# A change to a kernel

A Trainium2 kernel in Tile. Each change is traced through the code before it is run; then its result is given, and at the end why.

## The inputs

From the reference program:

~~~python
D_MODEL = 1024
BATCH = 1
SEQ = 256
DEPTH = 1
HEAD_DIM = 64
MOBA_HEADS = 8
MOBA_BLOCK = 256
MOBA_TOPK = 3
MOBA_Q_CHUNK = 8
DSA_HEADS = 8
DSA_TOPK = 256
DSA_Q_CHUNK = 16
IDX_HEADS = 8
IDX_DIM = 64
MEM_LEN = 256
X_HEADS = 4
X_HEAD_DIM = 128
ROPE_THETA = 10000.0
RMS_EPS = 1e-6
N_BRANCH = 3
MOBA_W = MOBA_HEADS * HEAD_DIM
DSA_W = DSA_HEADS * HEAD_DIM
X_W = X_HEADS * X_HEAD_DIM
IN_SIZES = (MOBA_W, MOBA_W, MOBA_W, MOBA_W, DSA_W, DSA_W, DSA_W, DSA_W,
            IDX_HEADS * IDX_DIM, IDX_DIM, IDX_HEADS, X_W, X_W, N_BRANCH * D_MODEL)
IN_WIDTH = 4 * MOBA_W + 4 * DSA_W + IDX_HEADS * IDX_DIM + IDX_DIM + IDX_HEADS + 2 * X_W + N_BRANCH * D_MODEL
kernel_name = 'hybrid_moba_dsa_xattn_gated_block'
NEG_INF = -jnp.inf
_drawn_inputs = setup_inputs
def setup_inputs(seed: int = 0) -> dict:
    key = jax.random.key(seed)
    ks = jax.random.split(key, 12)
    f32 = jnp.float32
    nrm = lambda k, shape, s: jax.random.normal(k, shape, f32) * s
    return {
        'x': nrm(ks[0], (BATCH, SEQ, D_MODEL), 1.0),
        'mem': nrm(ks[1], (BATCH, MEM_LEN, D_MODEL), 1.0),
        'g_in': 1.0 + nrm(ks[2], (DEPTH, D_MODEL), 0.02),
        'w_in': nrm(ks[3], (DEPTH, D_MODEL, IN_WIDTH), D_MODEL ** -0.5),
        'b_merge': nrm(ks[4], (DEPTH, N_BRANCH * D_MODEL), 0.1),
        'g_mem': 1.0 + nrm(ks[5], (DEPTH, D_MODEL), 0.02),
        'w_mem_kv': nrm(ks[6], (DEPTH, D_MODEL, 2 * X_W), D_MODEL ** -0.5),
        'w_up_moba': nrm(ks[7], (DEPTH, MOBA_W, D_MODEL), MOBA_W ** -0.5),
        'w_up_dsa': nrm(ks[8], (DEPTH, DSA_W, D_MODEL), DSA_W ** -0.5),
        'w_up_cross': nrm(ks[9], (DEPTH, X_W, D_MODEL), X_W ** -0.5),
        'w_out': nrm(ks[10], (DEPTH, D_MODEL, D_MODEL), D_MODEL ** -0.5),
        'g_final': 1.0 + nrm(ks[11], (D_MODEL,), 0.02),
    }
def setup_inputs(seed=0):
    import zlib
    import numpy as np
    out = dict(_drawn_inputs(seed))
    spreads = {}
    factors = {'g_in': 5.924, 'b_merge': 8.0, 'g_mem': 8.0, 'g_final': 2.828}
    for name, (base, spread) in spreads.items():
        noise = np.random.default_rng([zlib.crc32(name.encode()), seed]).standard_normal(out[name].shape)
        drawn = base * np.exp(spread * noise) if base else spread * noise
        out[name] = __import__('jax').numpy.asarray(drawn.astype(out[name].dtype))
    for name, factor in factors.items():
        out[name] = (out[name] * factor).astype(out[name].dtype)
    return out
~~~

## The kernel

This version passes the check below.

~~~python
from collections import defaultdict
from contextlib import ExitStack
import concourse.bass as bass
import concourse.tile as tile
from concourse import mybir
from concourse._compat import with_exitstack
F32 = mybir.dt.float32
F32R = mybir.dt.float32r
AF = mybir.ActivationFunctionType
OP = mybir.AluOpType
AX = mybir.AxisListType
P = 128
S = 256
D = 1024
NK = D // P
NH = 8
HD = 64
XH = 4
TOPK = 64
EPS = 1e-6
NEG = -1e30
TAKEN = -3e38
IN_BLOCKS = [
    ("i0", [(4096, 256), (4672, 8)]),
    ("i1", [(4352, 256), (4608, 64)]),
    ("mq", [(0, 512)]),
    ("mk0", [(512, 256)]),
    ("mk1", [(768, 256)]),
    ("mv", [(1024, 512)]),
    ("dq0", [(2048, 256)]),
    ("dq1", [(2304, 256)]),
    ("dk0", [(2560, 256)]),
    ("dk1", [(2816, 256)]),
    ("dv", [(3072, 512)]),
    ("xq0", [(4680, 256)]),
    ("xq1", [(4936, 256)]),
    ("mg0", [(1536, 256)]),
    ("mg1", [(1792, 256)]),
    ("dg0", [(3584, 256)]),
    ("dg1", [(3840, 256)]),
    ("xg0", [(5192, 256)]),
    ("xg1", [(5448, 256)]),
] + [(f"l{b}{c}", [(5704 + 1024 * b + 256 * c, 256)]) for b in range(3) for c in range(4)]
IN_BLOCKS = [
    (name + suffix, part)
    for name, parts in IN_BLOCKS
    for suffix, part in (
        (("", [(parts[0][0], P)]), ("+", [(parts[0][0] + P, P)]))
        if sum(c for _, c in parts) == 2 * P else (("", parts),)
    )
]
SPLIT_AHEAD = 3
LOAD_AHEAD = 6
WRAW = 4
WARM = 9
HALVED = 2
ORDER = (
    "mk0", "mk1", "dv", "i0", "i1", "xq0", "xq1", "dq0", "dq1", "dk0", "dk1", "xk0", "xk1",
    "xv", "dg0", "mg0", "mg1", "dg1", "xg0", "xg1", "l00", "l10", "u00", "l20", "u10", "u20",
    "l01", "u01", "l21", "l11", "u11", "u21", "l02", "u02", "l03", "l12", "l22", "l23", "u03",
    "u12", "l13", "u13", "u22", "u23",
)
LOAD_ROWS = 2.5
X_STATS = 7
IDX = (27, 28.5, 37)
TURNS = (('mq', 8.5, 14), ('mk', 13, 17), ('dq', 32.5, 35.5), ('dk', 38.5, 41.5))
M_PAIRS = ((20, 23.5), (23, 26), (25.5, 27.5), (27.5, 29.5))
D_PAIRS = ((45.5, 47.5), (47.5, 49), (49.5, 51.5), (53.5, 56))
X_HEADS = (43.5, 46, 48.5, 51)
GATES = 58
MEM = (7, 10.5, 13, 15.5, 23)
def block_places(blocks, nk):
    places, at = {}, 0
    for name, parts in blocks:
        n = sum(c for _, c in parts)
        places[name] = (at, n)
        at += P * nk * n
    return places
class Steps:
    def __init__(self):
        self.steps = []
        self.side = defaultdict(list)
        self.first = {}
        self.end = {}
    def add(self, load, mm):
        self.steps.append((load, mm))
    def at(self, step, fn, *args):
        self.side[step].append((fn, args))
@with_exitstack
def hybrid_layer_kernel(
    ctx: ExitStack,
    tc: tile.TileContext,
    x: bass.AP,
    xT: bass.AP,
    memT: bass.AP,
    x0g: bass.AP,
    w_in: bass.AP,
    w_kv: bass.AP,
    w_up: bass.AP,
    w_out: bass.AP,
    g_final: bass.AP,
    consts: bass.AP,
    out: bass.AP,
):
    nc = tc.nc
    const = ctx.enter_context(tc.tile_pool(name="const", bufs=1))
    raws = ctx.enter_context(tc.tile_pool(name="raws", bufs=4))
    ws = ctx.enter_context(tc.tile_pool(name="ws", bufs=SPLIT_AHEAD + 2))
    work = ctx.enter_context(tc.tile_pool(name="work", bufs=2))
    keep = ctx.enter_context(tc.tile_pool(name="keep", bufs=1))
    psum = ctx.enter_context(tc.tile_pool(name="psum", bufs=1, space=bass.MemoryType.PSUM))
    ctx.enter_context(tc.manual_schedule(engines={mybir.EngineType.PE, mybir.EngineType.Pool}))
    in_places = block_places(IN_BLOCKS, NK)
    plan = Steps()
    at = plan.at
    def k4(nm, dt=F32):
        return keep.tile([P, 4, S], dt, name=nm, tag="t4", bufs=6)
    def v4(nm):
        return keep.tile([P, 4, S], F32, name=nm, tag="v4", bufs=2)
    cst = const.tile([P, 512], F32, name="cst")
    x_first = const.tile([P, S + 2 * NK + 24], F32, name="x_first")
    ones = const.tile([P, P], F32, name="ones")
    eps_t = const.tile([P, 1], F32, name="eps_t")
    tab = const.tile([P, 2, P], F32, name="tab")
    tabT = const.tile([P, 2, S], F32, name="tabT")
    bias_c = const.tile([P, 3 * P], F32, name="bias_c")
    iw = const.tile([P, 2, NH], F32, name="iw")
    rB = const.tile([P, S], F32, name="rB")
    mB = const.tile([P, S], F32, name="mB")
    xs_rstd = const.tile([P, 2], F32, name="xs_rstd")
    ident_r = const.tile([P, P], F32R, name="ident_r")
    x_rstd = const.tile([P, 2], F32, name="x_rstd")
    m_rstd = const.tile([P, 2], F32, name="m_rstd")
    tab0 = cst[:, 0:256].rearrange("p (t c) -> p t c", t=2)
    ident = cst[:, 256:384]
    causal = cst[:, 384:512]
    acts = {}
    def load_act(src_t, gcol, nm, pair):
        if pair == 0:
            acts[nm, "raw"] = raws.tile([P, NK, S], F32, name=f"{nm}T", tag="xr", bufs=1)
            acts[nm] = [
                keep.tile([P, NK, S], F32R, name=f"{nm}{p}", tag=f"{nm}{p}") for p in ("hi", "lo")
            ]
        hi, lo = acts[nm]
        raw = acts[nm, "raw"][:, 2 * pair : 2 * pair + 2, :]
        if nm == "x" and pair == 0:
            nc.sync.dma_start(x_first, x0g)
            load_weights(0, 0)
            nc.sync.dma_start(raw[:, 1, :], src_t[:, 1, :])
            load_weights(0, 1)
        else:
            nc.sync.dma_start(raw, src_t[:, 2 * pair : 2 * pair + 2, :])
        return lambda: split_act(raw, hi, lo, gcol, pair, nm)
    def split_act(raw, hi, lo, gcol, pair, nm):
        for j in range(2):
            k = 2 * pair + j
            g = x_first[:, S + gcol + k : S + gcol + k + 1]
            src = x_first[:, 0:S] if nm == "x" and k == 0 else raw[:, j, :]
            nc.scalar.activation(hi[:, k, :], src, AF.Copy, scale=g)
            nc.vector.scalar_tensor_tensor(
                lo[:, k, :], src, g, hi[:, k, :].bitcast(F32),
                op0=OP.mult, op1=OP.subtract,
            )
        if nm == "e":
            square_sum(raw, nm, pair)
    def square_sum(raw, nm, pair):
        sq = work.tile([P, 2, S], F32, name=f"{nm}sq{pair}", tag=("esq" if pair == 0 else "gate"),
                       bufs=(1 if pair == 0 else 3))
        nc.scalar.activation(sq, raw, AF.Square)
        if pair == 0:
            acts[nm, "sq"] = sq
        else:
            nc.vector.tensor_tensor(acts[nm, "sq"], acts[nm, "sq"], sq, op=OP.add)
    def row_sums(nm):
        ps = psum.tile([P, 512], F32, name=f"{nm}ss", tag="tp", bufs=1)
        for t in range(2):
            for j in range(2):
                nc.tensor.matmul(
                    ps[:, t : t + 1], acts[nm, "sq"][:, j, t * P : (t + 1) * P], ones[:, 0:1],
                    start=j == 0, stop=j == 1,
                )
        return ps[:, 0:2]
    def rsqrt(r, ss, nm):
        v, sd, e = (work.tile([P, 2], F32, name=f"{nm}n{i}", tag=f"n{i}") for i in range(3))
        nc.vector.tensor_scalar(v, ss, 1.0 / D, EPS, op0=OP.mult, op1=OP.add)
        nc.scalar.activation(sd, v, AF.Sqrt)
        nc.vector.reciprocal(r, sd)
        nc.vector.tensor_tensor(e, r, r, op=OP.mult)
        nc.vector.tensor_tensor(e, e, v, op=OP.mult)
        nc.vector.tensor_scalar(e, e, -0.5, 1.5, op0=OP.mult, op1=OP.add)
        nc.vector.tensor_tensor(r, r, e, op=OP.mult)
    loaded, halves = {}, {}
    def load_weights(s, j=None):
        src, off, nk_all, n, k0, nk = plan.steps[s][0]
        if not j:
            loaded[s] = raws.tile([P, nk, n], F32, name=f"w{s}r", tag="wraw", bufs=WRAW)
        a, b = (0, nk) if j is None else (j, j + 1)
        v = bass.AP(
            tensor=src.tensor, offset=src.offset + off + (k0 + a) * n,
            ap=[[nk_all * n, P], [1, (b - a) * n]],
        )
        nc.sync.dma_start(loaded[s][:, a:b, :].rearrange("p k n -> p (k n)"), v)
    def split_weights(s):
        raw = loaded.pop(s)
        shape = list(raw.shape)
        hi = ws.tile(shape, F32R, name=f"w{s}h", tag="whi")
        lo = ws.tile(shape, F32R, name=f"w{s}l", tag="wlo")
        part = 1 if s < HALVED else shape[1]
        for j in range(0, shape[1], part):
            ks = slice(j, j + part)
            nc.scalar.copy(hi[:, ks, :], raw[:, ks, :])
            nc.vector.tensor_sub(lo[:, ks, :], raw[:, ks, :], hi[:, ks, :].bitcast(F32))
        halves[s] = (hi, lo)
    def product(ps, a, b, first, last):
        (ah, al), (bh, bl) = a, b
        nc.tensor.matmul(ps, ah, bh, start=first, stop=False)
        nc.tensor.matmul(ps, ah, bl, start=False, stop=False)
        nc.tensor.matmul(ps, al, bh, start=False, stop=last)
    accs = {}
    def acc_bank(nm):
        tag, bufs = {"mq1": ("sc", 2), "mk0": ("y", 1)}.get(nm[0:3], ("mm", 4))
        return psum.tile([P, 512], F32, name=f"{nm}ps", tag=tag, bufs=bufs)
    def acc_tiles(nm):
        accs[nm] = [acc_bank(f"{nm}_{t}") for t in range(2)]
    def gemm(nm, act, src, place, nk=NK):
        off, n = place
        plan.first[nm] = len(plan.steps)
        for k0 in range(0, nk, 2):
            def mm(w, half, k0=k0):
                if k0 + half == 0:
                    acc_tiles(nm)
                a = act()
                for kk in (half,):
                    k = k0 + kk
                    for t in range(2):
                        tok = slice(t * P, (t + 1) * P)
                        product(
                            accs[nm][t][:, :n], (a[0](k, tok), a[1](k, tok)),
                            (w[0][:, kk, :], w[1][:, kk, :]), k == 0, k == nk - 1,
                        )
            plan.add((src, off, nk, n, k0, 2), mm)
        plan.end[nm] = len(plan.steps)
    def products_t(ps, w, act, ks, nk, cols):
        a = act()
        for kk, k in enumerate(ks):
            product(
                ps, (w[0][:, kk, cols], w[1][:, kk, cols]),
                (a[0](k, slice(0, S)), a[1](k, slice(0, S))), k == 0, k == nk - 1,
            )
    def gemm_t(nm, act, src, off):
        plan.first[nm] = len(plan.steps)
        for f in range(2):
            def mm(w, half, f=f):
                if f + half == 0:
                    accs[nm] = acc_bank(nm).rearrange("p (f s) -> p f s", f=2)
                products_t(
                    accs[nm][:, f, :], [p[:, 4 * half : 4 * half + 4, :] for p in w],
                    act, range(4 * half, 4 * half + 4), NK, slice(0, P),
                )
            plan.add((src, off + f * P * NK * P, NK, P, 0, NK), mm)
        plan.end[nm] = len(plan.steps)
    def gemm_u(nm, act, src, off):
        plan.first[nm] = len(plan.steps)
        def mm(w, half):
            if half == 0:
                accs[nm] = acc_bank(nm).rearrange("p (f s) -> p f s", f=2)
            products_t(accs[nm][:, half, :], w, act, range(4), 4, slice(half * P, half * P + P))
        plan.add((src, off, 4, 2 * P, 0, 4), mm)
        plan.end[nm] = len(plan.steps)
    def gemm_kv(nm, off):
        for k0 in range(0, NK, 4):
            def mm(w, half, k0=k0):
                if k0 + half == 0:
                    accs[nm] = [acc_bank(f"{nm}_{f}")[:, 0:S] for f in range(2)]
                for f in range(2):
                    products_t(
                        accs[nm][f], [p[:, 2 * half : 2 * half + 2, :] for p in w], act_m,
                        range(k0 + 2 * half, k0 + 2 * half + 2), NK, slice(f * P, f * P + P),
                    )
            plan.add((w_kv, off, NK, 2 * P, k0, 4), mm)
        plan.end[nm] = len(plan.steps)
    def gemm_k(nm, act, src, place):
        off, n = place
        for k0 in range(0, NK, 2):
            def mm(w, half, k0=k0):
                if k0 + half == 0:
                    for hf in range(2):
                        accs[f"{nm}{hf}"] = [acc_bank(f"{nm}{hf}_{f}")[:, 0:S] for f in range(2)]
                for f in range(4):
                    products_t(
                        accs[f"{nm}{f // 2}"][f % 2], [p[:, half : half + 1, :] for p in w],
                        act, (k0 + half,), NK, slice(f * P, f * P + P),
                    )
            plan.add((src, off, NK, n, k0, 2), mm)
    def blocks_of(pair):
        return [lambda k, c, p=p: p[:, k, c] for p in pair]
    def act_x():
        return blocks_of(acts["x"])
    def act_m():
        return blocks_of(acts["e"])
    gated_y, u_split = {}, {}
    gemm("mv", act_x, w_in, in_places["mv"])
    gemm_k("mq", act_x, w_in, in_places["mq"])
    plan.steps = [plan.steps[4 * b + r] for r in range(4) for b in range(2)]
    plan.end.update({"mv": 7, "mq": 8, "mq0": 8, "mq1": 8})
    for nm in ORDER:
        if nm in ("i0", "i1", "dv"):
            gemm(nm, act_x, w_in, in_places[nm])
        elif nm == "xv":
            gemm(nm, act_m, w_kv, (P * NK * 512, 512))
        elif nm[0:2] == "xk":
            gemm_kv(nm, P * NK * 256 * int(nm[2]))
        elif nm[0] == "u":
            b, c = int(nm[1]), int(nm[2])
            gemm_u(nm, lambda b=b: blocks_of(gated_y[b]), w_up, (4 * b + c) * P * 4 * 256)
        else:
            gemm_t(nm, act_x, w_in, in_places[nm][0])
    end = plan.end
    def rope(z, nh, t, r, nm):
        w = nh * HD
        t1 = work.tile([P, 512], F32, name=f"{nm}t1", tag="t1")
        t2 = work.tile([P, 512], F32, name=f"{nm}t2", tag="t2")
        c = tab[:, t, 0:HD].unsqueeze(1).to_broadcast([P, nh, HD])
        s = tab[:, t, HD : 2 * HD].rearrange("p (a d) -> p a d", a=2)
        s = s.unsqueeze(1).to_broadcast([P, nh, 2, HD // 2])
        z3 = z.rearrange("p (h d) -> p h d", h=nh)
        sw = bass.AP(
            tensor=z.tensor, offset=z.offset + HD // 2,
            ap=[list(z.ap[0]), [HD, nh], [-(HD // 2), 2], [1, HD // 2]],
        )
        nc.vector.tensor_tensor(t1[:, :w].rearrange("p (h d) -> p h d", h=nh), z3, c, op=OP.mult)
        nc.vector.tensor_tensor(
            t2[:, :w].rearrange("p (h a d) -> p h a d", h=nh, a=2), sw, s, op=OP.mult
        )
        nc.vector.tensor_tensor(r, t1[:, :w], t2[:, :w], op=OP.add)
    def nat_tile(nm):
        return work.tile([P, 512], F32, name=nm, tag="nat", bufs=3)
    idx = {}
    def idx_evac0():
        for t in range(2):
            idx["nat", t] = nat_tile(f"iq{t}")
            z = accs["i0"][t]
            rope(z[:, 0:256], 4, t, idx["nat", t][:, 0:256], f"i0{t}")
            nc.vector.tensor_scalar(
                iw[:, t, :], z[:, 256:264], x_rstd[:, t : t + 1], float(NH**-0.5),
                op0=OP.mult, op1=OP.mult,
            )
    def idx_evac1():
        for t in range(2):
            z = accs["i1"][t]
            rope(z[:, 0:256], 4, t, idx["nat", t][:, 256:512], f"i1{t}")
            ik = work.tile([P, HD], F32, name=f"ik{t}", tag="ik")
            rope(z[:, 256:320], 1, t, ik, f"ik{t}")
            qs = idx["qs", t] = k4(f"iqs{t}", F32R).rearrange("p a b -> p (a b)").rearrange(
                "p (h d) -> p h d", h=NH
            )
            ks = work.tile([P, 2, P], F32R, name=f"iks{t}", tag="iks")
            q3 = idx["nat", t].rearrange("p (h d) -> p h d", h=NH)
            nc.scalar.copy(qs[:, :, 0:HD], q3)
            nc.vector.tensor_sub(qs[:, :, HD:P], q3, qs[:, :, 0:HD].bitcast(F32))
            nc.scalar.copy(ks[:, 0, 0:HD], ik)
            nc.vector.tensor_sub(ks[:, 0, HD:P], ik, ks[:, 0, 0:HD].bitcast(F32))
            nc.gpsimd.tensor_copy(ks[:, 1, 0:HD], ks[:, 0, HD:P])
            nc.gpsimd.tensor_copy(ks[:, 1, HD:P], ks[:, 0, 0:HD])
            idx["ks", t] = ks
    def idx_transpose(t):
        if t == 0:
            idx["q"] = [k4(f"iqT{j}", F32R) for j in range(2)]
            idx["k"] = keep.tile([P, 2, S], F32R, name="ikT", tag="ikT")
            for nm in ("sel", "acc", "wk"):
                idx[nm] = keep.tile([P, 3 * P], F32, name=nm, tag=nm)
        tok = slice(t * P, (t + 1) * P)
        for j in range(2):
            tp = psum.tile([P, 4, P], F32R, name=f"iqt{t}{j}", tag="sc", bufs=2)
            for g in range(4):
                nc.tensor.transpose(tp[:, g, :], idx["qs", t][:, 4 * j + g, :], ident_r)
            nc.scalar.copy(idx["q"][j][:, :, tok], tp)
        tp = psum.tile([P, 2, S], F32R, name=f"ikt{t}", tag="sc", bufs=2)
        for j in range(2):
            nc.tensor.transpose(tp[:, j, 0:P], idx["ks", t][:, j, :], ident_r)
        nc.vector.tensor_copy(idx["k"][:, :, tok], tp[:, :, 0:P])
    PARTS = ((0, slice(0, P)), (1, slice(P, 3 * P)))
    def scores(tiles, nm, b):
        q, k = ([big[nm + x, p] for p in range(2)] for x in "qk")
        for q0, c, n in ((0, 0, P), (P, P, S)):
            for i, (qp, kp) in enumerate(((0, 0), (0, 1), (1, 0))):
                for e in range(2):
                    own = slice(HD * e, HD * e + HD)
                    nc.tensor.matmul(
                        tiles[e][:, c : c + n], q[qp][own, b, q0 : q0 + P], k[kp][own, b, 0:n],
                        start=i == 0, stop=i == 2,
                    )
    def idx_head(g):
        lg = psum.tile([P, 512], F32, name=f"lg{g}", tag="sc", bufs=2)
        q = idx["q"][g // 4][:, g % 4, :]
        for q0, q1, c, n in ((0, P, 0, P), (P, S, P, S)):
            for j in range(2):
                nc.tensor.matmul(
                    lg[:, c : c + n], q[:, q0:q1], idx["k"][:, j, 0:n], start=j == 0, stop=j == 1
                )
        rl = work.tile([P, 3 * P], F32, name=f"rl{g}", tag="ms")
        nc.scalar.activation(rl, lg[:, : 3 * P], AF.Relu, scale=HD**-0.5)
        acc = idx["acc"]
        for t, c in PARTS:
            nc.vector.scalar_tensor_tensor(
                acc[:, c], rl[:, c], iw[:, t, g : g + 1], (bias_c if g == 0 else acc)[:, c],
                op0=OP.mult, op1=OP.add,
            )
    def idx_round(r):
        src, wk = idx["acc" if r == 0 else "wk"], idx["wk"]
        m8 = [work.tile([P, 8], F32, name=f"m8_{r}{t}", tag="m8", bufs=4) for t in range(2)]
        for t, c in PARTS:
            nc.vector.max(m8[t], src[:, c])
        for t, c in PARTS:
            nc.vector.match_replace(
                out=wk[:, c], in_to_replace=m8[t], in_values=src[:, c], imm_value=TAKEN
            )
    def idx_select():
        sel = idx["sel"]
        nc.vector.tensor_scalar(sel, idx["wk"], TAKEN / 2, NEG, op0=OP.is_gt, op1=OP.mult)
        nc.vector.tensor_add(sel, sel, bias_c)
    big = {}
    def qk_evac(nm, hf):
        if hf == 0:
            big[nm] = k4(f"{nm}T")
        dst, z = big[nm][:, 2 * hf : 2 * hf + 2, :], accs[f"{nm}{hf}"]
        if nm == "mq":
            for f in range(2):
                nc.scalar.copy(dst[:, f, :], z[f])
        else:
            nc.scalar.copy(dst, z)
    def qk_swap(nm):
        sw = work.tile([P, 4, S], F32, name=f"{nm}sw", tag="sw", bufs=1)
        for p in range(0, P, 32):
            nc.sync.dma_start(sw[p : p + 32], big[nm][p ^ 32 : (p ^ 32) + 32])
        big[nm, "sw"] = sw
    def qk_rope(nm):
        q, sw = big[nm], big.pop((nm, "sw"))
        cos, sin = (tabT[:, j, :].unsqueeze(1).to_broadcast([P, 4, S]) for j in range(2))
        nc.vector.tensor_tensor(q, q, cos, op=OP.mult)
        nc.vector.tensor_tensor(sw, sw, sin, op=OP.mult)
        nc.vector.tensor_tensor(q, q, sw, op=OP.add)
    def qk_halves(nm):
        hi, lo = (
            keep.tile([P, 4, S], F32R, name=f"{nm}{p}", tag=f"{nm[1]}{p}") for p in ("hi", "lo")
        )
        nc.scalar.copy(hi, big[nm])
        nc.vector.tensor_sub(lo, big[nm], hi.bitcast(F32))
        big[nm, 0], big[nm, 1] = hi, lo
    def pair_rows(r):
        return r.unsqueeze(1).to_broadcast([P, 2, S])
    def xk_evac(hf):
        if hf == 0:
            big["xk"] = (k4("xkh", F32R), k4("xkl", F32R))
        kh, kl = (p[:, 2 * hf : 2 * hf + 2, :] for p in big["xk"])
        sk = work.tile([P, 2, S], F32, name=f"xk{hf}", tag="nat", bufs=3)
        for f in range(2):
            nc.vector.tensor_tensor(sk[:, f, :], accs[f"xk{hf}"][f], mB, op=OP.mult)
        nc.scalar.copy(kh, sk)
        nc.vector.tensor_sub(kl, sk, kh.bitcast(F32))
    def xq_evac(hf):
        if hf == 0:
            big["xq"] = raws.tile([P, 2, 4, S], F32R, name="xqT", tag="xr", bufs=1)
        z = accs[f"xq{hf}"]
        qh, ql = (big["xq"][:, p, 2 * hf : 2 * hf + 2, :] for p in range(2))
        nc.scalar.copy(qh, z)
        nc.vector.tensor_sub(ql, z, qh.bitcast(F32))
    def xv_evac():
        big["xv"] = [
            k4(nm, F32R).rearrange("p a b -> p (a b)").rearrange("p (t d) -> p t d", t=2)
            for nm in ("xvh", "xvl")
        ]
        for t in range(2):
            z, r = accs["xv"][t], m_rstd[:, t : t + 1]
            vh, vl = (p[:, t, :] for p in big["xv"])
            nc.scalar.activation(vh, z, AF.Copy, scale=r)
            nc.vector.scalar_tensor_tensor(
                vl, z, r, vh.bitcast(F32), op0=OP.mult, op1=OP.subtract
            )
    def v_evac(nm, rstd):
        big[nm] = v4(f"{nm}N").rearrange("p a b -> p (a b)").rearrange("p (t d) -> p t d", t=2)
        for t in range(2):
            nc.scalar.activation(big[nm][:, t, :], accs[nm][t], AF.Copy, scale=rstd[:, t : t + 1])
    prs = {}
    def self_scores(nm, b, bias):
        tiles = [
            psum.tile([P, 512], F32, name=f"{nm}sc{2 * b + e}", tag="sc", bufs=2) for e in range(2)
        ]
        scores(tiles, nm, b)
        for hd, sc in zip((2 * b, 2 * b + 1), tiles):
            ms = work.tile([P, 3 * P], F32, name=f"{nm}ms{hd}", tag="ms")
            st = work.tile([P, 6], F32, name=f"{nm}st{hd}", tag="st", bufs=4)
            pr = work.tile([P, 4 * P], F32, name=f"{nm}pr{hd}", tag="pr", bufs=4)
            for t, c in PARTS:
                nc.vector.tensor_tensor_reduce(
                    out=ms[:, c], in0=sc[:, c], in1=bias()[:, c], op0=OP.add, op1=OP.min,
                    scale=-(HD**-0.5), scalar=3e38, accum_out=st[:, t : t + 1],
                )
                big["last_exp"] = nc.scalar.activation(
                    pr[:, c], ms[:, c], AF.Exp, bias=st[:, t : t + 1], scale=-1.0,
                    accum_out=st[:, 2 + t : 3 + t],
                )
            prs[nm, hd] = (pr, st)
    def self_scale(nm, hd):
        pr, st = prs[nm, hd]
        nc.vector.reciprocal(st[:, 4:6], st[:, 2:4])
        for t, c in PARTS:
            nc.gpsimd.tensor_scalar_mul(pr[:, c], pr[:, c], st[:, 4 + t : 5 + t])
    def self_transpose(nm, hd):
        pr, _ = prs[nm, hd]
        tp = psum.tile([P, 512], F32, name=f"{nm}pt{hd}", tag="tp", bufs=1)
        for q in range(3):
            nc.tensor.transpose(tp[:, q * P : (q + 1) * P], pr[:, q * P : (q + 1) * P], ident)
        pt = work.tile([P, 4 * P], F32, name=f"{nm}ps{hd}", tag="pt")
        nc.scalar.copy(pt[:, 0 : 3 * P], tp[:, 0 : 3 * P])
        prs[nm, hd] = pt
    def self_values(nm, hd):
        pt, v = prs.pop((nm, hd)), big[nm + "v"]
        b, r0 = hd // 2, HD * (hd % 2)
        if hd == 0:
            big[nm + "y"] = k4(f"{nm}yT")
        if hd % 2 == 0:
            big[nm + "ya"] = psum.tile([P, 512], F32, name=f"{nm}ya{b}", tag="y", bufs=1)
        ya = big[nm + "ya"]
        vc = slice(hd * HD, (hd + 1) * HD)
        nc.tensor.matmul(ya[r0 : r0 + HD, 0:S], v[:, 0, vc], pt[:, 0:S], start=True, stop=False)
        nc.tensor.matmul(
            ya[r0 : r0 + HD, P:S], v[:, 1, vc], pt[:, S : 3 * P], start=False, stop=True
        )
        if hd % 2:
            nc.vector.tensor_copy(big[nm + "y"][:, b, :], ya[:, 0:S])
    def cross_scores(hd):
        sc = psum.tile([P, 2, S], F32, name=f"xsc{hd}", tag="sc", bufs=2)
        kT = [p[:, hd, :] for p in big["xk"]]
        for t in range(2):
            tok = slice(t * P, (t + 1) * P)
            product(sc[:, t, :], [big["xq"][:, p, hd, tok] for p in range(2)], kT, True, True)
        st = work.tile([P, 6], F32, name=f"xst{hd}", tag="st", bufs=4)
        nc.vector.tensor_reduce(st[:, 0:2], sc, axis=AX.X, op=OP.max, negate=True)
        nc.vector.tensor_tensor(st[:, 0:2], st[:, 0:2], xs_rstd, op=OP.mult)
        pr = work.tile([P, 4 * P], F32, name=f"xpr{hd}", tag="pr", bufs=4)
        pr3 = pr.rearrange("p (t c) -> p t c", t=2)
        for t in range(2):
            big["last_exp"] = nc.scalar.activation(
                pr3[:, t, :], sc[:, t, :], AF.Exp, bias=st[:, t : t + 1],
                scale=xs_rstd[:, t : t + 1], accum_out=st[:, 2 + t : 3 + t],
            )
        prs["x", hd] = (pr3, st)
    def cross_scale(hd):
        pr, st = prs["x", hd]
        nc.vector.reciprocal(st[:, 4:6], st[:, 2:4])
        for t in range(2):
            nc.gpsimd.tensor_scalar_mul(pr[:, t, :], pr[:, t, :], st[:, 4 + t : 5 + t])
    def cross_transpose(hd):
        pr, _ = prs["x", hd]
        tp = psum.tile([P, 512], F32, name=f"xpt{hd}", tag="tp", bufs=1)
        for k in range(2):
            for t in range(2):
                c = k * S + t * P
                nc.tensor.transpose(tp[:, c : c + P], pr[:, t, k * P : (k + 1) * P], ident)
        ph = work.tile([P, 2, S], F32R, name=f"xph{hd}", tag="pt")
        pl = work.tile([P, 2, S], F32R, name=f"xpl{hd}", tag="gate", bufs=3)
        tp3 = tp.rearrange("p (k c) -> p k c", k=2)
        nc.scalar.copy(ph, tp3)
        nc.vector.tensor_sub(pl, tp3, ph.bitcast(F32))
        prs["x", hd] = (ph, pl)
    def cross_values(hd):
        pt = prs.pop(("x", hd))
        if hd == 0:
            big["xy"] = v4("yxT")
        ya = psum.tile([P, 512], F32, name=f"xya{hd}", tag="y", bufs=1)
        fs = slice(hd * P, (hd + 1) * P)
        for k in range(2):
            product(
                ya[:, 0:S], [p[:, k, fs] for p in big["xv"]], [p[:, k, :] for p in pt],
                k == 0, k == 1,
            )
        nc.vector.tensor_copy(big["xy"][:, hd, :], ya[:, 0:S])
    def gate_norm(nm, hf):
        zn = work.tile([P, 2, S], F32, name=f"{nm}zn{hf}", tag="nat", bufs=3)
        nc.vector.tensor_tensor(zn, accs[f"{nm}{hf}"], pair_rows(rB), op=OP.mult)
        big[nm, hf] = zn
    def gate_apply(nm, b, hf, yT):
        if hf == 0:
            gated_y[b] = (k4(f"{nm}yh", F32R), k4(f"{nm}yl", F32R))
        yh, yl = gated_y[b]
        zn = big.pop((nm, hf))
        fs = slice(2 * hf, 2 * hf + 2)
        sg = work.tile([P, 2, S], F32, name=f"{nm}sg{hf}", tag="t2")
        with tc.issue_after(big["last_exp"].ins):
            nc.scalar.activation(sg, zn, AF.Sigmoid)
        nc.gpsimd.tensor_tensor(zn, zn, big[yT][:, fs, :], op=OP.mult)
        nc.vector.tensor_tensor(sg, sg, zn, op=OP.mult)
        nc.scalar.copy(yh[:, fs, :], sg)
        nc.vector.tensor_sub(yl[:, fs, :], sg, yh[:, fs, :].bitcast(F32))
    gts = {}
    def logit_evac(b, c):
        z = accs[f"l{b}{c}"]
        gt = work.tile([P, 2, S], F32, name=f"gt{b}{c}", tag="gate", bufs=3)
        nc.vector.tensor_tensor(gt, z, pair_rows(rB), op=OP.mult)
        for f in range(2):
            j = S + 2 * NK + 8 * b + 2 * c + f
            nc.scalar.activation(gt[:, f, :], gt[:, f, :], AF.Sigmoid, bias=x_first[:, j : j + 1])
        gts[b, c] = gt
        if (b, c) == (2, 3):
            nc.scalar.activation(ss[:, 7:8], gt[:, 1, 0:1], AF.Sqrt)
    def up_evac(b, c):
        gt, z = gts.pop((b, c)), accs[f"u{b}{c}"]
        if (b, c) == (0, 0):
            big["u"] = keep.tile([P, NK, S], F32, name="u", tag="ehi")
        u = big["u"][:, 2 * c : 2 * c + 2, :]
        nc.vector.tensor_tensor(u if b == 0 else gt, z, gt, op=OP.mult)
        if b:
            adder = nc.vector if (b, c) == (2, 3) else nc.gpsimd
            adder.tensor_tensor(u, u, gt, op=OP.add)
    def u_halves(c):
        us = k4(f"us{c}", F32R)
        u = big["u"][:, 2 * c : 2 * c + 2, :]
        nc.scalar.copy(us[:, 0:2, :], u)
        nc.vector.tensor_sub(us[:, 2:4, :], u, us[:, 0:2, :].bitcast(F32))
        u_split[c] = us
    ss = const.tile([P, 8], F32, name="ss")
    def load_tail():
        big["gf"] = gf = work.tile([P, D], F32, name="gf", tag="sw", bufs=1)
        nc.sync.dma_start(
            gf, bass.AP(tensor=g_final.tensor, offset=g_final.offset, ap=[[0, P], [1, D]])
        )
        big["xn"] = keep.tile([P, 2, D], F32, name="xn", tag="elo")
        for t in range(2):
            nc.sync.dma_start(big["xn"][:, t, :], x[t * P : (t + 1) * P, :])
    def out_acc(c, t, lo, hi):
        if lo and ("o", c, t) not in accs:
            accs["o", c, t] = psum.tile([P, 512], F32, name=f"o{c}{t}h", tag="sc", bufs=2)
        return accs["o", c, t][:, 0 : hi - lo] if lo else accs[f"o{c}"][t][:, lo:hi]
    def out_piece(c, t, q, w, lo, hi):
        us = u_split[q]
        tok = slice(t * P, (t + 1) * P)
        for kk in range(2):
            product(
                out_acc(c, t, lo, hi), (us[:, kk, tok], us[:, 2 + kk, tok]),
                (w[0][:, kk, lo:hi], w[1][:, kk, lo:hi]),
                q + kk == 0, (q, kk) == (3, 1),
            )
    def out_evac(c, t, lo, hi, col):
        xs = big["xn"][:, t, c * 512 + lo : c * 512 + hi]
        nc.vector.tensor_add(xs, out_acc(c, t, lo, hi), xs)
        junk = work.tile([P, 512], F32, name=f"junk{t}{c}{lo}", tag="t1")
        nc.scalar.activation(
            junk[:, 0 : hi - lo], xs, AF.Square, accum_out=ss[:, 4 * t + col : 4 * t + col + 1]
        )
        if c == 0:
            nc.gpsimd.tensor_tensor(xs, xs, big["gf"][:, 0:512], op=OP.mult)
    def out_partial(t, n):
        part = ss[:, 4 * t + 3 : 4 * t + 4]
        nc.vector.tensor_reduce(part, ss[:, 4 * t : 4 * t + n], axis=AX.X, op=OP.add)
        nc.vector.tensor_scalar(part, part, 1.0 / D, EPS, op0=OP.mult, op1=OP.add)
    def out_norm(t, n):
        fs = work.tile([P, 2], F32, name=f"fs{t}", tag="fs")
        nc.scalar.activation(
            fs[:, 1:2], ss[:, 4 * t + n : 4 * t + n + 1], AF.Sqrt,
            bias=ss[:, 4 * t + 3 : 4 * t + 4], scale=1.0 / D,
        )
        nc.vector.reciprocal(fs[:, 0:1], fs[:, 1:2])
        rows = out[t * P : (t + 1) * P, :]
        x0, x1 = (big["xn"][:, t, c * 512 : (c + 1) * 512] for c in range(2))
        nc.scalar.activation(x0, x0, AF.Copy, scale=fs[:, 0:1])
        nc.vector.scalar_tensor_tensor(
            x1, x1, fs[:, 0:1], big["gf"][:, 512:1024], op0=OP.mult, op1=OP.mult
        )
        nc.scalar.dma_start(rows[:, 0:512], x0)
        nc.sync.dma_start(rows[:, 512:1024], x1)
    def out_place(c, q):
        return (w_out, c * P * NK * 512, NK, 512, 2 * q, 2)
    for c in range(2):
        for q in range(2):
            def mm(w, half, c=c, q=q):
                if q + half == 0:
                    acc_tiles(f"o{c}")
                for lo, hi in ((0, 256), (256, 512)) if (c, half) == (1, 1) else ((0, 512),):
                    out_piece(c, half, q, w, lo, hi)
            plan.add(out_place(c, q), mm)
    tail_w = {}
    for c in range(2):
        for q in range(2, 4):
            def mm(w, half, c=c, q=q):
                if half:
                    return
                tail_w[c, q] = w
                out_piece(c, 0, q, w, 0, 512)
                if q == 3:
                    out_evac(c, 0, 0, 512, c)
                    if c == 0:
                        out_partial(0, 1)
                if (c, q) != (1, 3):
                    return
                out_norm(0, 1)
                for lo, hi, cc, col in ((0, 512, 0, 0), (0, 256, 1, 1), (256, 512, 1, 2)):
                    for q2 in range(2, 4):
                        out_piece(cc, 1, q2, tail_w[cc, q2], lo, hi)
                    out_evac(cc, 1, lo, hi, col)
                    if col == 1:
                        out_partial(1, 2)
                out_norm(1, 2)
            plan.add(out_place(c, q), mm)
    at(end["i0"], idx_evac0)
    at(end["i1"], idx_evac1)
    for t in range(2):
        at(IDX[0] + t, idx_transpose, t)
    for g in range(NH):
        at(IDX[1] + g / 2, idx_head, g)
    for r in range(TOPK // 8):
        at(IDX[2] + r, idx_round, r)
    at(IDX[2] + TOPK // 8, idx_select)
    for nm, swap, turn in TURNS:
        for hf in range(2):
            at(end[f"{nm}{hf}"], qk_evac, nm, hf)
        at(swap, qk_swap, nm)
        at(turn, qk_rope, nm)
        at(turn + 0.5, qk_halves, nm)
    at(end["mq"] + 0.5, v_evac, "mv", x_rstd)
    at(end["dv"], v_evac, "dv", x_rstd)
    def attend(nm, starts, bias):
        for b, (s0, s1) in enumerate(starts):
            at(s0, self_scores, nm, b, bias)
            for e in range(2):
                at(s0 + 0.5 + 0.5 * e, self_scale, nm, 2 * b + e)
                at(s1 + e, self_transpose, nm, 2 * b + e)
                at(s1 + 1 + e, self_values, nm, 2 * b + e)
    attend("m", M_PAIRS, lambda: bias_c)
    attend("d", D_PAIRS, lambda: idx["sel"])
    x_rows = []
    def load_rows():
        for t in range(2):
            rows = keep.tile([P, 4, S], F32, name=f"x_rows{t}", tag=("khi", "klo")[t])
            rows = rows.rearrange("p a b -> p (a b)")
            nc.sync.dma_start(rows, x[t * P : (t + 1) * P, :])
            x_rows.append(rows)
    def start_stats():
        sums = work.tile([P, 2], F32, name="xss", tag="xss", bufs=1)
        for t in range(2):
            junk = work.tile([P, D], F32, name=f"xjunk{t}", tag="sw", bufs=1)
            nc.scalar.activation(junk, x_rows[t], AF.Square, accum_out=sums[:, t : t + 1])
        rsqrt(x_rstd, sums, "x")
        nc.vector.tensor_scalar_mul(xs_rstd, x_rstd, float(P**-0.5))
        nc.vector.tensor_copy(ident_r, ident)
        for t in range(2):
            nc.vector.tensor_scalar_mul(tab[:, t, :], tab0[:, t, :], x_rstd[:, t : t + 1])
    def make_bias():
        nc.gpsimd.memset(bias_c[:, P : 2 * P], 0.0)
        nc.gpsimd.tensor_copy(bias_c[:, 0:P], causal)
        nc.gpsimd.tensor_copy(bias_c[:, 2 * P : 3 * P], causal)
    def rstd_rows(rstd, dst, nm):
        tp = psum.tile([P, 512], F32, name=f"{nm}t", tag="tp", bufs=1)
        for t in range(2):
            nc.tensor.transpose(
                tp[:, t * P : (t + 1) * P], rstd[:, t : t + 1].to_broadcast([P, P]), ident
            )
        nc.vector.tensor_copy(dst, tp[:, 0:S])
    at(LOAD_ROWS, load_rows)
    at(X_STATS, start_stats)
    at(X_STATS, make_bias)
    at(X_STATS + 2, rstd_rows, x_rstd, rB, "rB")
    at(
        X_STATS + 2.5, nc.vector.tensor_tensor, tabT, tabT,
        rB.unsqueeze(1).to_broadcast([P, 2, S]), OP.mult,
    )
    mem_split = {}
    def mem_load(pair):
        mem_split[pair] = load_act(memT, NK, "e", pair)
    for pair, s0 in enumerate(MEM[0:4]):
        at(s0, mem_load, pair)
        at(s0 + 3, lambda p=pair: mem_split[p]())
    def mem_stats():
        rsqrt(m_rstd, row_sums("e"), "e")
    at(MEM[4], mem_stats)
    at(MEM[4] + 2, rstd_rows, m_rstd, mB, "mB")
    for hf in range(2):
        at(end[f"xk{hf}"], xk_evac, hf)
        at(end[f"xq{hf}"], xq_evac, hf)
    at(end["xv"], xv_evac)
    for hd, h0 in enumerate(X_HEADS):
        at(h0, cross_scores, hd)
        at(h0 + 0.5, cross_scale, hd)
        at(h0 + 2, cross_transpose, hd)
        at(h0 + 3.5, cross_values, hd)
    for b, nm in enumerate(("mg", "dg", "xg")):
        for hf in range(2):
            e = end[f"{nm}{hf}"]
            at(e, gate_norm, nm, hf)
            at(max(e + 1, GATES + 2 * b + hf), gate_apply, nm, b, hf, nm[0] + "y")
        for c in range(4):
            at(end[f"l{b}{c}"], logit_evac, b, c)
            at(end[f"u{b}{c}"], up_evac, b, c)
    for c in range(4):
        at(end[f"u2{c}"] + 0.5, u_halves, c)
    at(end["u01"], load_tail)
    nc.vector.memset(ones, 1.0)
    nc.vector.memset(eps_t, EPS)
    nc.scalar.copy(ss[:, 3:4], eps_t)
    n = len(plan.steps)
    warm = psum.tile([P, 512], F32, name="warm", tag="tp", bufs=1)
    for _ in range(WARM):
        nc.tensor.matmul(warm[:, 0:P], ones, ones, start=True, stop=True)
    first = [load_act(xT, 0, "x", 0)]
    for s in range(1, LOAD_AHEAD):
        if s < HALVED:
            load_weights(s, 0)
            load_weights(s, 1)
        else:
            load_weights(s)
        if s in (1, 3, 5):
            first.append(load_act(xT, 0, "x", len(first)))
    for s in range(-SPLIT_AHEAD, n):
        p, rest = divmod(s + SPLIT_AHEAD, 2)
        if p < 4 and not rest:
            first[p]()
        if s == 1:
            nc.sync.dma_start(cst, consts[:, 0:512])
            nc.sync.dma_start(tabT.rearrange("p t c -> p (t c)"), consts[:, 512:1024])
        for fn, args in plan.side.pop(s, []):
            fn(*args)
        if LOAD_AHEAD <= s + LOAD_AHEAD < n:
            load_weights(s + LOAD_AHEAD)
        if s + SPLIT_AHEAD < n:
            split_weights(s + SPLIT_AHEAD)
        if s >= 0:
            w = halves.pop(s)
            plan.steps[s][1](w, 0)
            for fn, args in plan.side.pop(s + 0.5, []):
                fn(*args)
            plan.steps[s][1](w, 1)
    assert not plan.side
def kernel(x, mem, g_in, w_in, b_merge, g_mem, w_mem_kv, w_up_moba, w_up_dsa, w_up_cross, w_out,
           g_final):
    import numpy as np
    import concourse.bacc as bacc
    from concourse.bass_utils import run_bass_kernel_spmd
    def rows(w):
        return np.asarray(w).reshape(-1, P, w.shape[-1]).transpose(1, 0, 2)
    def blocks(w, parts):
        r = rows(w)
        return [
            np.concatenate([r[:, :, a : a + n] for a, n in p], axis=2).reshape(-1) for p in parts
        ]
    quarters = [[(256 * c, 256)] for c in range(4)]
    halves = [[(0, 512)], [(512, 512)]]
    inv = np.power(10000.0, -np.arange(32) * (2.0 / 64))
    ang = np.arange(S)[:, None] * inv[None, :]
    cos, sin = np.cos(ang), np.sin(ang)
    tab = np.concatenate([cos, cos, -sin, sin], axis=1).astype(np.float32)
    consts = np.zeros((P, 1024), np.float32)
    consts[:, 0:256] = tab.reshape(2, P, P).transpose(1, 0, 2).reshape(P, 256)
    half = np.tile(np.concatenate([-sin.T, sin.T]), (2, 1))
    consts[:, 512:1024] = np.concatenate([np.tile(cos.T, (4, 1)), half], axis=1)
    consts[:, 256:384] = np.eye(P, dtype=np.float32)
    consts[:, 384:512] = np.where(np.arange(P)[None, :] > np.arange(P)[:, None], NEG, 0.0)
    x0, m0 = np.asarray(x)[0], np.asarray(mem)[0]
    arrays = {
        "x": x0,
        "xT": rows(x0.T),
        "memT": rows(m0.T),
        "x0g": np.concatenate(
            [x0.T[0:P], np.asarray(g_in)[0].reshape(NK, P).T, np.asarray(g_mem)[0].reshape(NK, P).T,
             np.asarray(b_merge)[0].reshape(3 * NK, P).T],
            axis=1,
        ),
        "w_in": np.concatenate(blocks(np.asarray(w_in)[0], [p for _, p in IN_BLOCKS])),
        "w_kv": np.concatenate(
            blocks(np.asarray(w_mem_kv)[0], [[(0, 256)], [(256, 256)], [(512, 512)]])
        ),
        "w_up": np.concatenate(
            [b for w in (w_up_moba, w_up_dsa, w_up_cross) for b in blocks(np.asarray(w)[0], quarters)]
        ),
        "w_out": np.concatenate(blocks(np.asarray(w_out)[0], halves)),
        "g_final": np.asarray(g_final),
        "consts": consts,
    }
    arrays = {n: np.ascontiguousarray(a) for n, a in arrays.items()}
    nc = bacc.Bacc("TRN2", target_bir_lowering=False, num_devices=1)
    args = [
        nc.dram_tensor(n, a.shape, mybir.dt.from_np(a.dtype), kind="ExternalInput").ap()
        for n, a in arrays.items()
    ]
    args.append(nc.dram_tensor("out", (S, D), F32, kind="ExternalOutput").ap())
    with tile.TileContext(nc) as tc:
        hybrid_layer_kernel(tc, *args)
    r = run_bass_kernel_spmd(nc, [arrays], core_ids=[0])
    return r.results[0]["out"].reshape(1, S, D)
~~~

## The check

Each version is built for the chip and then run in the instruction-level simulator with its race detector on. The run must end, and the outputs must be finite and agree with the reference within bounds. A version can fail by a data race, a semaphore race, a deadlock, NaN or inf, wrong values, a read of memory that it has not written, or a refusal by the build. The simulator fills memory that was never written with NaN and refuses most reads of bytes that still belong to an earlier tile. Tile gives a tile its slot at its first write; tiles of one tag take their slots in the order in which the code first writes them, while other ready work may be reordered; a deadlock over slots is found when the kernel is built.

## Change 1, to the kernel above

~~~diff
--- before.py
+++ after.py
@@ -64,6 +64,7 @@
 X_STATS = 7
 IDX = (27, 28.5, 37)
 TURNS = (('mq', 8.5, 14), ('mk', 13, 17), ('dq', 32.5, 35.5), ('dk', 38.5, 41.5))
+DV_HALVES = 36
 M_PAIRS = ((20, 23.5), (23, 26), (25.5, 27.5), (27.5, 29.5))
 D_PAIRS = ((45.5, 47.5), (47.5, 49), (49.5, 51.5), (53.5, 56))
 X_HEADS = (43.5, 46, 48.5, 51)
@@ -115,8 +116,6 @@
     at = plan.at
     def k4(nm, dt=F32):
         return keep.tile([P, 4, S], dt, name=nm, tag="t4", bufs=6)
-    def v4(nm):
-        return keep.tile([P, 4, S], F32, name=nm, tag="v4", bufs=2)
     cst = const.tile([P, 512], F32, name="cst")
     x_first = const.tile([P, S + 2 * NK + 24], F32, name="x_first")
     ones = const.tile([P, P], F32, name="ones")
@@ -164,8 +163,8 @@
         if nm == "e":
             square_sum(raw, nm, pair)
     def square_sum(raw, nm, pair):
-        sq = work.tile([P, 2, S], F32, name=f"{nm}sq{pair}", tag=("esq" if pair == 0 else "gate"),
-                       bufs=(1 if pair == 0 else 3))
+        sq = work.tile([P, 2, S], F32, name=f"{nm}sq{pair}", tag=("nat" if pair == 0 else "gate"),
+                       bufs=3)
         nc.scalar.activation(sq, raw, AF.Square)
         if pair == 0:
             acts[nm, "sq"] = sq
@@ -477,10 +476,29 @@
             nc.vector.scalar_tensor_tensor(
                 vl, z, r, vh.bitcast(F32), op0=OP.mult, op1=OP.subtract
             )
-    def v_evac(nm, rstd):
-        big[nm] = v4(f"{nm}N").rearrange("p a b -> p (a b)").rearrange("p (t d) -> p t d", t=2)
-        for t in range(2):
-            nc.scalar.activation(big[nm][:, t, :], accs[nm][t], AF.Copy, scale=rstd[:, t : t + 1])
+    def v_tiles(nm):
+        big[nm + "v"] = [
+            keep.tile([P, 2, 512], F32R, name=f"{nm}v{p}", tag=f"v{p}") for p in ("hi", "lo")
+        ]
+        return big[nm + "v"]
+    def v_evac():
+        vh, vl = v_tiles("m")
+        for t in range(2):
+            z, r = accs["mv"][t], x_rstd[:, t : t + 1]
+            nc.scalar.activation(vh[:, t, :], z, AF.Copy, scale=r)
+            nc.vector.scalar_tensor_tensor(
+                vl[:, t, :], z, r, vh[:, t, :].bitcast(F32), op0=OP.mult, op1=OP.subtract
+            )
+    def v_keep():
+        big["dvN"] = keep.tile([P, 2, 512], F32, name="dvN", tag="dvN")
+        for t in range(2):
+            nc.scalar.activation(
+                big["dvN"][:, t, :], accs["dv"][t], AF.Copy, scale=x_rstd[:, t : t + 1]
+            )
+    def v_halves():
+        vh, vl = v_tiles("d")
+        nc.scalar.copy(vh, big["dvN"])
+        nc.vector.tensor_sub(vl, big["dvN"], vh.bitcast(F32))
     prs = {}
     def self_scores(nm, b, bias):
         tiles = [
@@ -490,7 +508,7 @@
         for hd, sc in zip((2 * b, 2 * b + 1), tiles):
             ms = work.tile([P, 3 * P], F32, name=f"{nm}ms{hd}", tag="ms")
             st = work.tile([P, 6], F32, name=f"{nm}st{hd}", tag="st", bufs=4)
-            pr = work.tile([P, 4 * P], F32, name=f"{nm}pr{hd}", tag="pr", bufs=4)
+            pr = work.tile([P, 4 * P], F32, name=f"{nm}pr{hd}", tag="pr", bufs=3)
             for t, c in PARTS:
                 nc.vector.tensor_tensor_reduce(
                     out=ms[:, c], in0=sc[:, c], in1=bias()[:, c], op0=OP.add, op1=OP.min,
@@ -506,29 +524,37 @@
         nc.vector.reciprocal(st[:, 4:6], st[:, 2:4])
         for t, c in PARTS:
             nc.gpsimd.tensor_scalar_mul(pr[:, c], pr[:, c], st[:, 4 + t : 5 + t])
+    def pt_tiles(nm):
+        return [
+            work.tile([P, 2, 3 * P], F32R, name=f"{nm}{p}", tag=f"pt{p}", bufs=1) for p in "hl"
+        ]
     def self_transpose(nm, hd):
-        pr, _ = prs[nm, hd]
-        tp = psum.tile([P, 512], F32, name=f"{nm}pt{hd}", tag="tp", bufs=1)
+        pr, _ = prs.pop((nm, hd))
+        b, e = hd // 2, hd % 2
+        if e == 0:
+            prs[nm, "t", b] = pt_tiles(f"{nm}pt{b}")
+        ph, pl = (p[:, e, :] for p in prs[nm, "t", b])
+        tp = psum.tile([P, 512], F32, name=f"{nm}tp{hd}", tag="tp", bufs=1)
         for q in range(3):
             nc.tensor.transpose(tp[:, q * P : (q + 1) * P], pr[:, q * P : (q + 1) * P], ident)
-        pt = work.tile([P, 4 * P], F32, name=f"{nm}ps{hd}", tag="pt")
-        nc.scalar.copy(pt[:, 0 : 3 * P], tp[:, 0 : 3 * P])
-        prs[nm, hd] = pt
-    def self_values(nm, hd):
-        pt, v = prs.pop((nm, hd)), big[nm + "v"]
-        b, r0 = hd // 2, HD * (hd % 2)
-        if hd == 0:
+        nc.scalar.copy(ph, tp[:, 0 : 3 * P])
+        nc.vector.tensor_sub(pl, tp[:, 0 : 3 * P], ph.bitcast(F32))
+    def self_values(nm, b):
+        ph, pl = prs.pop((nm, "t", b))
+        vh, vl = big[nm + "v"]
+        if b == 0:
             big[nm + "y"] = k4(f"{nm}yT")
-        if hd % 2 == 0:
-            big[nm + "ya"] = psum.tile([P, 512], F32, name=f"{nm}ya{b}", tag="y", bufs=1)
-        ya = big[nm + "ya"]
-        vc = slice(hd * HD, (hd + 1) * HD)
-        nc.tensor.matmul(ya[r0 : r0 + HD, 0:S], v[:, 0, vc], pt[:, 0:S], start=True, stop=False)
-        nc.tensor.matmul(
-            ya[r0 : r0 + HD, P:S], v[:, 1, vc], pt[:, S : 3 * P], start=False, stop=True
-        )
-        if hd % 2:
-            nc.vector.tensor_copy(big[nm + "y"][:, b, :], ya[:, 0:S])
+        ya = psum.tile([P, 512], F32, name=f"{nm}ya{b}", tag="y", bufs=1)
+        ya = ya.rearrange("p (e q) -> p e q", e=2)
+        fs = slice(b * P, (b + 1) * P)
+        for k, o, c in ((0, slice(0, S), slice(0, S)), (1, slice(P, S), slice(S, 3 * P))):
+            product(
+                ya[:, :, o], (vh[:, k, fs], vl[:, k, fs]), (ph[:, :, c], pl[:, :, c]),
+                k == 0, k == 1,
+            )
+        for e in range(2):
+            own = slice(HD * e, HD * e + HD)
+            nc.scalar.copy(big[nm + "y"][own, b, :], ya[own, e, :])
     def cross_scores(hd):
         sc = psum.tile([P, 2, S], F32, name=f"xsc{hd}", tag="sc", bufs=2)
         kT = [p[:, hd, :] for p in big["xk"]]
@@ -538,7 +564,7 @@
         st = work.tile([P, 6], F32, name=f"xst{hd}", tag="st", bufs=4)
         nc.vector.tensor_reduce(st[:, 0:2], sc, axis=AX.X, op=OP.max, negate=True)
         nc.vector.tensor_tensor(st[:, 0:2], st[:, 0:2], xs_rstd, op=OP.mult)
-        pr = work.tile([P, 4 * P], F32, name=f"xpr{hd}", tag="pr", bufs=4)
+        pr = work.tile([P, 4 * P], F32, name=f"xpr{hd}", tag="pr", bufs=3)
         pr3 = pr.rearrange("p (t c) -> p t c", t=2)
         for t in range(2):
             big["last_exp"] = nc.scalar.activation(
@@ -558,7 +584,7 @@
             for t in range(2):
                 c = k * S + t * P
                 nc.tensor.transpose(tp[:, c : c + P], pr[:, t, k * P : (k + 1) * P], ident)
-        ph = work.tile([P, 2, S], F32R, name=f"xph{hd}", tag="pt")
+        ph = work.tile([P, 2, S], F32R, name=f"xph{hd}", tag="t1")
         pl = work.tile([P, 2, S], F32R, name=f"xpl{hd}", tag="gate", bufs=3)
         tp3 = tp.rearrange("p (k c) -> p k c", k=2)
         nc.scalar.copy(ph, tp3)
@@ -567,7 +593,7 @@
     def cross_values(hd):
         pt = prs.pop(("x", hd))
         if hd == 0:
-            big["xy"] = v4("yxT")
+            big["xy"] = keep.tile([P, NK, S], F32, name="yxT", tag="elo")
         ya = psum.tile([P, 512], F32, name=f"xya{hd}", tag="y", bufs=1)
         fs = slice(hd * P, (hd + 1) * P)
         for k in range(2):
@@ -717,15 +743,16 @@
         at(swap, qk_swap, nm)
         at(turn, qk_rope, nm)
         at(turn + 0.5, qk_halves, nm)
-    at(end["mq"] + 0.5, v_evac, "mv", x_rstd)
-    at(end["dv"], v_evac, "dv", x_rstd)
+    at(end["mq"] + 0.5, v_evac)
+    at(end["dv"], v_keep)
+    at(DV_HALVES, v_halves)
     def attend(nm, starts, bias):
         for b, (s0, s1) in enumerate(starts):
             at(s0, self_scores, nm, b, bias)
             for e in range(2):
                 at(s0 + 0.5 + 0.5 * e, self_scale, nm, 2 * b + e)
                 at(s1 + e, self_transpose, nm, 2 * b + e)
-                at(s1 + 1 + e, self_values, nm, 2 * b + e)
+            at(s1 + 1.5, self_values, nm, b)
     attend("m", M_PAIRS, lambda: bias_c)
     attend("d", D_PAIRS, lambda: idx["sel"])
     x_rows = []
~~~

### Trace

1. The hunks, in order.
- `DV_HALVES = 36` is added.
- `v4` is removed (`keep`, 2 slots of 4096 B).
- `esq0` moves from tag `esq` to `nat` (3 slots).
- `v_evac` now writes F32R `vhi` and `vlo`, [P,2,512], one slot each. `v_keep` writes `dvN`, and `v_halves` splits it.
- `pr` goes from 4 slots to 3.
- `pt_tiles` adds tags `pth` and `ptl`, [P,2,384] F32R, one slot each.
- `self_values` runs per pair: six F32R matmuls into `ya` [P,2,256] and two ScalarE copies.
- `xpr` gets `bufs=3`, and `xph` moves from `pt` to `t1`.
- `yxT` moves to tag `elo`, shape [P,8,256].
- The schedule puts `v_keep` at `end["dv"]`, `v_halves` at 36 and `self_values` at `s1 + 1.5`.

2. Step numbers. `mv` and `mq` fill steps 0-7. Then come mk0 8-9, mk1 10-11, dv 12-15, i0 16-19, i1 20-23, xq0 24-25, xq1 26-27, dq 28-31, dk 32-35, xk0 36-37, xk1 38-39, xv 40-43, dg0 44-45, mg0 46-47, mg1 48-49, dg1 50-51, xg0 52-53, xg1 54-55, l00 56-57, l10 58-59 and u00 60. So `end["dv"]` = 16, i0 20, i1 24, xk0 38, xk1 40 and xv 44. PE and Pool are under `tc.manual_schedule`, so a PE instruction placed before a slot's release can close a cycle.

3. Names. `v_tiles` stores `big[nm + "v"]`, giving "mv" and "dv", which is what `self_values` reads. "mv" is written at 8.5 and first read at 25. "dv" is written at 36 and first read at 49. `v_keep` at 16 uses `x_rstd` from step 7. `prs.pop((nm, hd))` runs at `s1 + e`, after `self_scale` at `s0 + 0.5 + 0.5e`. The tightest pair, d1, scales at 48 and 48.5 and transposes at 49 and 50. Every name exists before its read.

4. Does `nat` run out? `esq0` is written at 10, added to at 13.5, 16 and 18.5, and last read by `row_sums` on PE at 23. `iq0` and `iq1` are written at 20 and take slots two and three. They are released by the copies in `idx_evac1` at 24. The next `nat` tile is `xk0` at 38. Until then three tiles are live in three slots, so `esq0`, `iq0` and `iq1` do not wait.

5. `vhi`/`vlo`, one slot. The m tiles are last read by `self_values("m", 3)` at 29.5 + 1.5 = 31. The d tiles are written at 36 and first needed on PE at 49. The releasing matmuls precede 36 in PE order, so there is no cycle.

6. `pr`, three slots, m pass. Tiles 0 and 1 are written at 20, 2 and 3 at 23, 4 and 5 at 25.5, 6 and 7 at 27.5. Transposes run at 23.5, 24.5, 26, 27, 27.5, 28.5, 29.5 and 30.5.
- Tile 2 takes the free slot. Tile 3 needs tile 0 released at 23.5.
- Between 23 and 23.5, PE issues `row_sums`, the pair-1 scores and step 23 half 0. None needs tile 3. Transpose 0 needs only scale 0, issued on Pool at 20.5, and the `tp` bank, which `rsqrt` frees by reading.
- Tile 4 takes tile 1's slot (24.5). Tile 5 needs tile 2 released at 26.
- The pair-2 scores at 25.5 need both `sc` slots. Those are freed by the `tensor_tensor_reduce` reads of heads 2 and 3, which write `ms` and `st`, not `pr`.
- Tiles 6 and 7 need tiles 3 and 4 released, at 27 and 27.5. At 27 `attend` follows `idx_transpose(0)`, which takes `sc` slots that are released by the reduces of heads 4 and 5. The head-5 reduce needs the `ms` slot of head 3, freed once exp 3 runs after 23.5. Head 4 needs the slot of head 2. Both are free in time.
- At 27.5 the scores of pair 3 come later in the list than pair 2's transpose of head 4, because pairs are appended in order. Tile 7 therefore finds a slot.

7. `pr`, d and cross pass. Writes are x0 43.5, d0 and d1 45.5, x1 46, d2 and d3 47.5, x2 48.5, d4 and d5 49.5, x3 51, d6 and d7 53.5. Releases are x0 45.5, d0 47.5, x1 48, d1 48.5, d2 49, d3 50, x2 50.5, d4 51.5, d5 52.5 and x3 53.
- x1 is the fourth tile and takes x0's slot (45.5).
- d2 waits for d0 (47.5, issued first), and d3 waits for x1's transpose at 48. The d2/d3 scores at 47.5 need both `sc` slots. One is held by `xsc1` until x1's exp, which has its slot. That transpose needs Pool scale x1 (46.5), which is ahead of scale d2 (48).
- x2 at 48.5 needs d1's release, the transpose at 48.5. It is listed before `cross_scores` and needs only scale d1 (46.5).
- d4 at 49.5 takes d2's slot (49). d5 waits for d3's transpose at 50. That needs Pool scale d3 (48.5), which is ahead of scale d4 (50).
- x3 at 51 takes x2's slot (50.5). That transpose needs scale x2 (49), whose exp has d1's slot.
- d6 and d7 find slots released at 51.5 and 52.5.
Each wait points backward in PE and Pool order.

8. `pth`/`ptl`, one slot each. m pairs are written at 23.5, 26, 27.5 and 29.5, and read at 25, 27.5, 29 and 31. At 27.5 `self_values(m, 1)` is appended before the transpose of head 4. The d pairs are written at 47.5, 49, 51.5 and 56, and read at 49, 50.5, 53 and 57.5. At 49 `values(d, 0)` likewise precedes the transpose of d2. The e = 1 half is written at `s1 + 1`, before the read at `s1 + 1.5`.

9. The value product. `ya` is 512 fp32, one bank. For k = 0 the output is `ya[:, :, 0:256]`, the whole bank, with `start=True` on the first matmul. The moving operand is `ph[:, :, 0:256]`, 512 elements, within the limit. Those columns hold keys 0-127 against queries 0-255. For k = 1 the output is `ya[:, :, 128:256]` with `ph[:, :, 256:384]`. The Trainium skill, "PSUM — Partial Sum Buffer", states that a matmul without `first_mm` adds where the bit is set, and k = 0 set every column. `fs` covers heads 2b and 2b+1, so rows 0-63 of e = 0 and rows 64-127 of e = 1 are the wanted blocks. `ya[own, e, :]` copies exactly those, on matching partitions 0 and 64. Both operands are F32R and the output is 128 partitions from 0. All of it lies in one bank with even, aligned runs.

10. `ph` and `pl` read `tp` from ScalarE and then VectorE. The subtraction reads `ph`, so it follows the copy and the two bank reads do not overlap. It has only one PSUM input.

11. `t1` and `elo`. `xph` tiles are written at 45.5, 48, 50.5 and 53, and released at 47, 49.5, 52 and 54.5. The rope `t1` tiles finish at 24, and `junk` comes at the tail. The tile is 2048 B, like `t1`. `elo` is last read by the xv matmuls at step 43, and `yxT` is first written at 47. Only `[:, 0:4, :]` is written, and `gate_apply` reads `fs` within 0:4, at 62 and 63. `xn` takes the slot at `end["u01"]`: l20 61-62, u10 63, u20 64, l01 65-66, u01 67, so 68, which is after 63.

12. Space per partition. Removed: `v4` 8192, `esq` 2048, one `pr` 2048, `pt` 4096, total 16384. Added: `vhi` and `vlo` 8192, `dvN` 4096, `pth` and `ptl` 6144, total 18432. Growth is 2048 B. The total in bytes:
- raws: 8192 + 16384 = 24576.
- ws: 10 × 4096 = 40960.
- keep: `t4` 24576, x and e halves 32768, q and k halves 16384, `ikT` 2048, `sel`/`acc`/`wk` 4608, new 12288, giving 92672.
- work: `nat` 6144, `gate` 6144, `t1` and `t2` 8192, `ms` 3072, `pr` 6144, `pt*` 6144, `sw` 4096, `iks` 2048, `ik` 512, small tags about 450, giving about 42950.
- const: about 11600.
The sum is about 212,760 against about 212,992 usable, per the Trainium skill, "SBUF — State Buffer". It fits by roughly 200 B. The padding of the small tiles and the exact limit are not given by the printed lines.

13. Weighing. No certain fault was found. The possible faults, in order, are an SBUF refusal on the thin margin of step 12, then a slot cycle on `pr`. The riskiest new access is the strided accumulation into `ya[:, :, o]`, closed by the `k == 0` start over the whole bank. The version is forecast to pass.

Verdict before the run: it passes the check (chance of passing: 66 in 100).

### Result

The version passed the check.

## Why change 1 passed

A near version deadlocked:

~~~text
DeadlockException: Deadlock detected!
Tile xn_3066 (needed by I-3067, InstDMACopy from kernel.py::655) is waiting for a slot of tag 'elo' of pool 'keep' (bufs=1); all of that tag's slots are held by yxT_2057.
Tile xp1h_2140 (needed by I-2142, InstTensorCopy from kernel.py::589) is waiting for a slot of tag 'pth' of pool 'work' (bufs=1); all of that tag's slots are held by dpt0h_2084.
Tile w53h_2299 (needed by I-2301, InstTensorCopy from kernel.py::210) is waiting for a slot of tag 'whi' of pool 'ws' (bufs=5); all of that tag's slots are held by w48h_1937, w49h_2022, w50h_2068, w51h_2148, w52h_2222.
[cut]
~~~

From that version to this one:

~~~diff
--- before.py
+++ after.py
@@ -585,5 +585,6 @@
                 c = k * S + t * P
                 nc.tensor.transpose(tp[:, c : c + P], pr[:, t, k * P : (k + 1) * P], ident)
-        ph, pl = (p[:, :, 0:S] for p in pt_tiles(f"xp{hd}"))
+        ph = work.tile([P, 2, S], F32R, name=f"xph{hd}", tag="t1")
+        pl = work.tile([P, 2, S], F32R, name=f"xpl{hd}", tag="gate", bufs=3)
         tp3 = tp.rearrange("p (k c) -> p k c", k=2)
         nc.scalar.copy(ph, tp3)
~~~

The tightest place is the one-slot pair `pth`/`ptl`. The rule comes from the code: `pt_tiles` has `bufs=1`, `tp` has `bufs=1`, and PE runs under `tc.manual_schedule`. A slot's release must therefore not stand behind a PE instruction that waits on the slot's next owner.

Here only self-attention uses the pair. `dpt0h` is written at 47.5 and 48.5 and read by `self_values` at 49, listed ahead of the next pair's transpose. The cross head stays out through `tag="t1"` and `tag="gate", bufs=3`. `xph` lives 45.5-47, 48-49.5, 50.5-52 and 53-54.5 in two otherwise idle slots.

The near version wrote `pt_tiles(f"xp{hd}")`. At 48, `xp1h_2140` waits for the `pth` slot held by `dpt0h_2084`, as the message says. The message is cut before the closing link. The code gives it, the one-slot `tp`: the blocked copy I-2142 leaves the cross transpose in that bank, the transpose at 48.5 waits for the bank, and PE never reaches `self_values` at 49. That fits `w48h_1937` still being held, since half 1 of step 48 follows 48.5. The `w53h_2299` and `xn_3066` waits follow from the stall. That deadlock gives no program, so nothing reached a chip. A chip run of this version: not run.

The trace in hindsight. The forecast was right. Steps 8 and 11 decided it: the `pth`/`ptl` lifetimes do not overlap, and `xph` sits in `t1`.

Step 7 is false where it says the transpose at 48.5 "needs only scale d1": it also needs the `tp` bank, which the cross transpose at 48 holds until `xph1` and `xpl1` are written. Step 12 is false in its sum. "const: about 11600" recounts to 11,036 B. "small tags about 450" recounts to 296 B before padding. The unpadded total is 212,036, not "about 212,760", so before padding "fits by roughly 200 B" is roughly 800 B against about 212,800. That step also rested on padding and a limit that the kernel does not print.

The pass settles both doubts of step 13 for the build and the simulator: SBUF fits, and three `pr` slots close no cycle. It settles nothing about the chip.

To carry over. When a change adds a one-slot tag to a kernel whose PE order is fixed by hand, list every tile of the tag with its first write and last read by step. Check that no new tile is written inside another's lifetime while it holds a one-slot PSUM bank that the release needs.
